# A change to a kernel

A Trainium2 kernel in raw Bass. Each change is traced through the code before it is run; then its result is given, and at the end why.

## The inputs

From the reference program:

~~~python
D_MODEL = 1024
BATCH = 1
SEQ = 512
DEPTH = 1
GMLP_WIDTH = 512
GMLP_GROUPS = 4
GMLP_GROUP_DIM = GMLP_WIDTH // GMLP_GROUPS
CHUNK = 128
ATTN_PATTERNS = ((128, 1), (512, 4), (2048, 16))
N_ATTN_GROUPS = len(ATTN_PATTERNS)
HEADS_PER_GROUP = 4
HEAD_DIM = 128
ATTN_GROUP_WIDTH = HEADS_PER_GROUP * HEAD_DIM
ATTN_WIDTH = N_ATTN_GROUPS * ATTN_GROUP_WIDTH
ROPE_DIM = HEAD_DIM // 4
ROPE_THETA = 500000.0
N_BRANCHES = 2
D_FF = 4 * D_MODEL
D_IN = 2 * GMLP_WIDTH + 3 * ATTN_WIDTH + N_BRANCHES * D_MODEL
NORM_EPS = 1e-6
MASK_VALUE = -1e30
DEPTH_2 = 2
CHUNK_2 = 64
N_MIXERS = 4
N_A = len(range(0, DEPTH_2, N_MIXERS))
N_B = len(range(1, DEPTH_2, N_MIXERS))
N_C = len(range(2, DEPTH_2, N_MIXERS))
N_D = len(range(3, DEPTH_2, N_MIXERS))
EPS = 1e-6
Q_BLOCK = 128
MLA_HEADS = 16
MLA_NOPE = 64
MLA_ROPE = 32
MLA_QK = MLA_NOPE + MLA_ROPE
MLA_V = 64
MLA_Q_RANK = 384
MLA_KV_RANK = 256
ROPE_BASE = 10000.0
ML_HEADS = 4
ML_QK = D_MODEL // 8
ML_V = D_MODEL // 4
def setup_inputs(seed=0):
    out = dict(first_inputs(seed))
    for name, value in second_inputs(seed + 1).items():
        if name != "x":
            out[name + "_2"] = value
    return out
def setup_inputs(seed=0):
    import zlib
    import numpy as np
    out = dict(_drawn_inputs(seed))
    spreads = {}
    factors = {'b_gate': 8.0,
     'ln_v_bias': 4.227,
     'norm_mix_2': 4.472,
     'norm_ffn_2': 3.105,
     'mla_q_norm_2': 8.0,
     'mla_kv_norm_2': 8.0,
     'mla_q_gain_2': 8.0,
     'mla_k_gain_2': 8.0,
     'mlstm_head_norm_2': 8.0}
    for name, (base, spread) in spreads.items():
        noise = np.random.default_rng([zlib.crc32(name.encode()), seed]).standard_normal(out[name].shape)
        drawn = base * np.exp(spread * noise) if base else spread * noise
        out[name] = __import__('jax').numpy.asarray(drawn.astype(out[name].dtype))
    for name, factor in factors.items():
        out[name] = (out[name] * factor).astype(out[name].dtype)
    return out
~~~

## The kernel

This version passes the check below. Parts that the changes do not touch are left out, as marked.

~~~python
from contextlib import ExitStack
import concourse.bass as bass
from concourse import mybir
P = 128
S = 512
D = 1024
NT = S // P
KD = D // P
UC = 2048
GW = 512
NG = 3
NH = 4
DH = 128
FF = 4 * D
FCH = 512
NF = FF // FCH
MH, MQK, MNOPE, MROPE, MV = 16, 96, 64, 32, 64
QR, KVR = 384, 256
LH, LQK, LV = 4, 128, 256
# ... lines 20 to 31 left out
MUL, ADD, SUB, MAXOP, MINOP, BYP = ALU.mult, ALU.add, ALU.subtract, ALU.max, ALU.min, ALU.bypass
class Count:
    def __init__(self, handle):
        self.sem, self.base = handle, 0
    def at(self, n):
        return self.base + n
# ... lines 38 to 43 left out
class Unit:
    def __init__(self, pieces, groups, cols, held):
        self.pieces, self.groups, self.cols, self.held = pieces, groups, cols, held
def mm3(pe, out, ah, al, bh, bl, start, stop):
    pe.matmul(out, ah, bh, start=start, stop=False)
    pe.matmul(out, ah, bl, start=False, stop=False)
    return pe.matmul(out, al, bh, start=False, stop=stop)
def plan_units(A):
# ... lines 52 to 54 left out
    def add(groups, *views, side=False, held=0):
        off, pieces, total = 0, [], sum(v.shape[1] * v.shape[2] for v in views)
        for v in views:
            k, n = v.shape[1], v.shape[2]
            pieces.append((off, k, n, v, total // k if side else n))
            off += n if side else k * n
        assert total <= UC
        units.append(Unit(pieces, groups, total, held))
    at = {}
# ... lines 64 to 70 stand in the diff
    at["att"] = len(units)
    for h in range(NH):
        for g in range(NG):
            c = (g * NH + h) * DH
            add(2, w_in[:, :, qc + c:qc + c + DH], w_in[:, :, kc + c:kc + c + DH])
        cs = [vc + (g * NH + h) * DH for g in range(NG)]
        for i in range(2):
            add((3, 2)[i], *(w_in[:, 4 * i:4 * i + 4, c:c + DH] for c in cs), side=True)
    at["gates"] = len(units)
    gc = 2 * GW + 3 * NG * NH * DH
    for j in range(2):
        for b in range(2):
            for d in range(2):
                c = gc + b * D + 512 * j + 256 * d
                add(2, w_in[:, :, c:c + 256])
        add(4, kpn(A["w_branch_a"][0])[:, :, 512 * j:512 * j + 512])
        add(4, kpn(A["w_branch_b"][0])[:, :, 512 * j:512 * j + 512])
    def square(name, w):
        at[name] = len(units)
        for j in range(4):
            add(4, kpn(w)[:, 4 * (j % 2):4 * (j % 2) + 4, 512 * (j // 2):512 * (j // 2) + 512], held=2 if j == 2 else 0)
    def ffn(name, up, down):
        at[name] = len(units)
        u, d = kpn(up), down.rearrange("(i k p) n -> i p k n", p=P, k=FCH // P)
        for i in range(NF):
            for c in range(2):
                add(2, u[:, :, FCH * i + 256 * c:FCH * i + 256 * c + 256])
            for c in range(2):
                add(4, d[i][:, :, 512 * c:512 * c + 512], held=2 if i == NF - 1 and c == 0 else 0)
# ... lines 100 to 103 left out
    for i in range(2):
        add(4, dq[:, 4 * i:4 * i + 4, :], dkv[:, 4 * i:4 * i + 4, 256:288], side=True, held=0 if i else 2)
# ... lines 106 to 123 left out
    for _ in range(2):
        add(0, kpn(A["w_in"][0])[:, 0:1, 0:128])
    return units, at
def build(nc, A, out, stop_after=99):
    with ExitStack() as ctx:
        def sb(name, shape, dt=F32):
            return ctx.enter_context(nc.sbuf_tensor(name, shape, dt))
        def count(name):
            return Count(ctx.enter_context(nc.semaphore(name)))
        units, at = plan_units(A)
        ld_total, groups_total, release, per = [], [], [], [0, 0]
        g = 0
        for u, un in enumerate(units):
# ... lines 137 to 140 left out
            release.append(g + un.held)
        RAW = sb("raw_weights", [P, 2, UC])
        WH = sb("weights_hi", [P, 2, UC], F32R)
        WL = sb("weights_lo", [P, 2, UC], F32R)
        NTH = sb("norm_T_hi", [P, KD, S], F32R)
        NTL = sb("norm_T_lo", [P, KD, S], F32R)
        AH = sb("act_T_hi", [P, 8, S], F32R)
        AL = sb("act_T_lo", [P, 8, S], F32R)
        X = sb("residual", [P, NT, D])
        IDENT = sb("ident", [P, P])
# ... lines 151 to 154 left out
        SM = sb("small", [P, 512])
# ... lines 156 to 158 left out
        NACOL = SM[:, 416:432].rearrange("p (t h) -> p t h", t=NT)
        PS = ctx.enter_context(nc.psum_tensor("psum", [P, 8, 512], F32))
        KEYROWS = sb("key_rows", [P, 1024])
        EPSC = SM[:, 162:163]
# ... lines 163 to 166 left out
        C_MISC, NCOL = 9, 9 * KD + QR // P + KVR // P
        def col(which, k):
            return COLS[:, which, k:k + 1]
        w_ld = [ctx.enter_context(nc.semaphore(f"weights_landed{i}")) for i in range(2)]
        w_hi = ctx.enter_context(nc.semaphore("weights_hi_made"))
        w_lo = ctx.enter_context(nc.semaphore("weights_lo_made"))
        gemm = ctx.enter_context(nc.semaphore("gemm_groups_done"))
        gcol = ctx.enter_context(nc.semaphore("gain_columns_landed"))
        param = count("params_landed")
# ... lines 176 to 187 left out
        v1 = count("vector_step")
# ... lines 189 to 208 left out
        n_s0 = count("norm_first_squares")
        n_s1 = count("norm_last_squares")
        n_m0 = count("norm_first_means")
        n_rt = count("norm_roots")
        n_rs = count("norm_rstd")
        n_xn = count("norm_scaled")
        n_tp = count("norm_transposed")
        n_th = count("norm_hi")
        n_tl = count("norm_lo")
# ... lines 218 to 229 left out
        n_xl = count("norm_last_scaled")
        drained = count("heads_gated")
        cleared = count("constants_set")
        n_sv = count("norm_squares_beside")
# ... lines 234 to 242 left out
        id_ld = count("identity_landed")
        cols_ld = count("gain_rows_landed")
        pre_ld = count("first_gain_rows_landed")
        x1_ld = count("second_tile_landed")
        first_ld = count("first_rows_landed")
        first_hi = count("first_rows_hi")
        first_lo = count("first_rows_lo")
        def load_unit(sp, u):
            if u >= 2:
                sp.wait_ge(w_lo, u - 1)
# ... lines 253 to 258 left out
        def split_hi(act, u):
            act.wait_ge(w_ld[u % 2], ld_total[u])
            if u >= 2:
                act.wait_ge(gemm, release[u - 2])
            c = units[u].cols
            act.activation(WH[:, u % 2, 0:c], RAW[:, u % 2, 0:c], ACT.Copy).then_inc(w_hi, 1)
        def split_lo(dve, u):
            dve.wait_ge(w_hi, u + 1)
            c = units[u].cols
            dve.tensor_tensor(WL[:, u % 2, 0:c], RAW[:, u % 2, 0:c],
                              WH[:, u % 2, 0:c].bitcast(F32), SUB).then_inc(w_lo, 1)
# ... lines 270 to 274 left out
        def group_T(pe, u, off, step, kt, bank, srch, srcl, k0=0, width=S, ready=None):
            for k in range(kt):
                if ready:
                    ready(pe, k)
                w = slice(off + k * step, off + k * step + P)
                mm = mm3(pe, PS[:, bank, 0:width], WH[:, u % 2, w], WL[:, u % 2, w],
                         srch[:, k0 + k, :], srcl[:, k0 + k, :], k == 0, k == kt - 1)
            return mm.then_inc(gemm, 1)
        def group_N(pe, u, off, step, n, kt, out_ap, t, srch, srcl, k0=0, ready=None):
            for k in range(kt):
                if ready:
                    ready(pe, k)
                w = slice(off + k * step, off + k * step + n)
                tt = slice(t * P, t * P + P)
                mm = mm3(pe, out_ap, srch[:, k0 + k, tt], srcl[:, k0 + k, tt],
                         WH[:, u % 2, w], WL[:, u % 2, w], k == 0, k == kt - 1)
            return mm.then_inc(gemm, 1)
# ... lines 292 to 296 left out
            return x.rearrange("p (r i) -> p r i", r=NT)
        def in_order(x):
            return x.rearrange("p (i r) -> p r i", r=NT)
        def norm_halves(which, banks_a, banks_b, part, whole=False, apart=False, behind=False):
            XN = SCR[:, 0:NT * D].rearrange("p (t d) -> p t d", t=NT)
# ... lines 302 to 309 stand in the diff
            class Steps:
                @staticmethod
                def first_sum(act, t):
                    act.activation(part(XN, 0, t), part(X, 0, t), ACT.Square, accum_out=s0[:, t:t + 1]).then_inc(s0c.sem, 1)
                @staticmethod
                def last_sum(act, t):
                    if whole:
                        act.activation(XN[:, t, :], X[:, t, :], ACT.Square, accum_out=s1[:, t:t + 1]).then_inc(s1c.sem, 1)
                    else:
                        act.activation(part(XN, 1, t), part(X, 1, t), ACT.Square, accum_out=s1[:, t:t + 1]).then_inc(s1c.sem, 1)
                        act.wait_ge(m0c.sem, m0c.at(t // 2 + 1))
                    act.wait_ge(s1c.sem, s1c.at(t + 1))
                    act.activation(root[:, t:t + 1], s1[:, t:t + 1], ACT.Sqrt, scale=1.0 / D,
                                   bias=EPSC if whole else m0[:, t:t + 1]).then_inc(rtc.sem, 1)
                @staticmethod
                def row_sum(act, t):
                    act.activation(XN[:, t, :], X[:, t, :], ACT.Square, accum_out=s1[:, t:t + 1]).then_inc(s1c.sem, 1)
                @staticmethod
                def row_roots(act):
                    act.wait_ge(m0c.sem, m0c.at(1))
                    act.activation(root, m0, ACT.Sqrt).then_inc(rtc.sem, 1)
                @staticmethod
                def row_means(dve):
                    dve.wait_ge(s1c.sem, s1c.at(NT))
                    dve.tensor_scalar(m0, s1, 1.0 / D, EPS, MUL, ADD).then_inc(m0c.sem, 1)
                    dve.wait_ge(m0c.sem, m0c.at(1))
                    dve.tensor_scalar(s0, m0, EPS, None, MUL).then_inc(m0c.sem, 1)
                @staticmethod
                def row_factors(dve):
# ... lines 339 to 374 stand in the diff
                    act.wait_ge(rsc.sem, rsc.at(2))
                    act.activation(XN[:, 3, :], X[:, 3, :], ACT.Copy, scale=rstd[:, 3:4]).then_inc(xlc.sem, 1)
                @staticmethod
                def turned(pe, h):
                    if behind:
                        pe.wait_ge(updated.sem, updated.at(2 * h + 2))
                    else:
                        pe.wait_ge(xnc.sem, xnc.at(3 if whole and h else 2 * h + 2))
                        if whole and h:
                            pe.wait_ge(xlc.sem, xlc.at(1))
                    for b, bank in enumerate((banks_a, banks_b)[h]):
                        for q in range(4):
# ... lines 387 to 392 stand in the diff
                    for b, bank in enumerate((banks_a, banks_b)[h]):
                        act.wait_ge(tpc.sem, tpc.at(4 * h + b + 1))
                        for q in range(2):
                            k = 2 * b + q
                            act.activation(NTH[:, k, half], PS[:, bank, 2 * q * P:2 * q * P + 2 * P], ACT.Copy,
                                           scale=col(which, k)).then_inc(thc.sem, 1)
                @staticmethod
                def hi_banks(act, h, bs):
                    half = slice(2 * h * P, 2 * h * P + 2 * P)
                    for b in bs:
                        bank = (banks_a, banks_b)[h][b]
                        act.wait_ge(tpc.sem, tpc.at(4 * h + b + 1))
                        for q in range(2):
                            k = 2 * b + q
                            act.activation(NTH[:, k, half], PS[:, bank, 2 * q * P:2 * q * P + 2 * P], ACT.Copy,
                                           scale=col(which, k)).then_inc(thc.sem, 1)
                @staticmethod
                def lo_banks(dve, h, bs):
                    half = slice(2 * h * P, 2 * h * P + 2 * P)
                    for b in bs:
                        bank = (banks_a, banks_b)[h][b]
                        dve.wait_ge(thc.sem, thc.at(KD * h + 2 * b + 2))
                        for q in range(2):
                            k = 2 * b + q
# ... lines 417 to 422 stand in the diff
                        dve.wait_ge(thc.sem, thc.at(KD * h + 2 * b + 2))
                        for q in range(2):
# ... lines 425 to 430 stand in the diff
                        if k % 2 == 0:
                            pe.wait_ge(tlc.sem, tlc.at(KD * h + k + 2))
                    return wait
            Steps.eps, Steps.factor, Steps.means_made, Steps.factor_made = s0, rstd, m0c, rsc
            return Steps
        def halves(x, b, t):
            return x[:, t, 512 * b:512 * b + 512]
        def gmlp(block):
# ... lines 439 to 446 left out
            BS = SCR[:, 9728:10240].rearrange("p (g s) -> p g s", g=4)
            VR = SCR[:, 10240:12288].rearrange("p (t e) -> p t e", t=NT)
            LG, LB = SCR[:, 14592:15104], SCR[:, 15104:15616]
            WS = SCR[:, 15616:16128].rearrange("p (g s) -> p g s", g=4)
            st = SM[:, 32:32 + 6 * NT].rearrange("p (t s) -> p t s", t=NT)
# ... lines 452 to 468 stand in the diff
                               (8 * C_N0, A["norm_mix_2"][0]), (8 * C_F0, A["norm_ffn_2"][0]),
                               (8 * C_N1, A["norm_mix_2"][1]), (8 * C_F1, A["norm_ffn_2"][1]),
                               (8 * C_HEAD, A["mlstm_head_norm_2"][0]), (8 * C_MISC, A["mla_q_norm_2"][0]),
                               (8 * C_MISC + 3, A["mla_kv_norm_2"][0]), (8 * C_GATE, A["b_gate"][0])):
                    n = v.shape[0] // P
# ... lines 474 to 476 left out
                sp.dma_start(LG, A["ln_v_gain"][0:1, :].to_broadcast([P, GW])).then_inc(stage_ld.sem, 16)
                sp.dma_start(LB, A["ln_v_bias"][0:1, :].to_broadcast([P, GW])).then_inc(stage_ld.sem, 16)
# ... lines 479 to 495 left out
            def _(pe):
                def gate_part(j, t, ready=None):
                    tt = slice(t * P, t * P + P)
                    for k in range(4):
                        if ready:
                            ready(pe, 4 * j + k)
                        w = slice(k * 512, k * 512 + 512)
# ... lines 503 to 527 stand in the diff
                pe.wait_ge(ev.sem, ev.at(1))
                for g in range(4):
                    mm = pe.transpose(PS[:, 4, g * P:g * P + P], WS[:, g, :], IDENT[:, :])
                mm.then_inc(tp.sem, 1)
                pe.wait_ge(cols_ld.sem, cols_ld.at(10 * 16))
                pe.wait_ge(ev.sem, ev.at(2))
                pe.transpose(PS[:, 5, 0:NCOL], ROWS[0:NCOL, :], IDENT[0:NCOL, 0:NCOL]).then_inc(tp.sem, 1)
                for j in range(2):
                    pe.wait_ge(w_lo, u0 + 2 + j + 1)
                    for c in range(2):
                        group_T(pe, u0 + 2 + j, c * P, 256, KD, 2 * j + c, NTH, NTL)
# ... lines 539 to 541 left out
                for g in range(4):
                    for c in range(NT):
                        mm = pe.matmul(PS[:, (5, 6, 7, 4)[g], c * P:c * P + P], VG[:, c, g * P:g * P + P],
                                       WST[:, g, :], start=True, stop=True)
                    mm.then_inc(tp.sem, 1)
# ... lines 547 to 569 stand in the diff
                def taken(g):
                    act.wait_ge(gemm, 8 + g + 1)
                    act.activation(UT[:, g, :], PS[:, g, :], ACT.Gelu_apprx_tanh).then_inc(ev.sem, 1)
                gated(0)
                gated(1)
# ... lines 575 to 580 left out
                act.activation(root, ve, ACT.Sqrt).then_inc(rt.sem, 1)
# ... lines 582 to 586 left out
                    act.wait_ge(xn.sem, xn.at(g + 1))
                    act.activation(AH[:, g, :], TMP[:, g, :], ACT.Copy).then_inc(th.sem, 1)
            @block.vector
            def _(dve):
                dve.memset(EPSC, EPS)
# ... lines 592 to 613 stand in the diff
                dve.wait_ge(tp.sem, tp.at(2))
                dve.tensor_copy(WST, PS[:, 4, :].rearrange("p (g s) -> p g s", g=4)).then_inc(bcd.sem, 1)
                dve.wait_ge(tp.sem, tp.at(3))
                dve.tensor_copy(COLS[:, C_PRE + 1:, :].rearrange("p a k -> p (a k)")[:, 0:NCOL - KD], PS[:, 5, KD:NCOL]).then_inc(v1.sem, 1)
                split_lo(dve, u0 + 3)
# ... lines 619 to 626 left out
                dve.tensor_scalar(ve, mv[:, :, 1], EPS, None, ADD).then_inc(v1.sem, 1)
                dve.wait_ge(rt.sem, rt.at(1))
                dve.reciprocal(rstd, root).then_inc(v1.sem, 1)
                dve.wait_ge(v1.sem, v1.at(5))
                for t in range(NT):
                    mm = dve.tensor_scalar(VG[:, t, :], VG[:, t, :], mv[:, t, 0:1], rstd[:, t:t + 1], SUB, MUL)
# ... lines 633 to 635 left out
                dve.tensor_tensor(VG, VG, LG.unsqueeze(1).to_broadcast([P, NT, GW]), MUL).then_inc(v1.sem, 1)
                dve.wait_ge(v1.sem, v1.at(7))
                dve.tensor_tensor(VG, VG, LB.unsqueeze(1).to_broadcast([P, NT, GW]), ADD).then_inc(v1.sem, 1)
                split_lo(dve, u0 + 4)
                for g in range(4):
                    dve.wait_ge(tp.sem, tp.at(g + 4))
                    dve.wait_ge(ev.sem, ev.at(4 + g + 1))
                    dve.tensor_tensor(TMP[:, g, :].rearrange("p (r c i) -> p c i r", r=NT, c=NT),
                                      PS[:, (5, 6, 7, 4)[g], :].rearrange("p (c i r) -> p c i r", c=NT, r=NT),
                                      BS[:, g, :].rearrange("p (i r) -> p i r", r=NT).unsqueeze(1).to_broadcast([P, NT, 32, NT]),
                                      ADD).then_inc(a1.sem, 1)
                    dve.wait_ge(a1.sem, a1.at(g + 1))
                    dve.tensor_tensor(TMP[:, g, :], TMP[:, g, :], UT[:, g, :], MUL).then_inc(xn.sem, 1)
                for g in range(4):
                    dve.wait_ge(th.sem, th.at(g + 1))
                    dve.tensor_tensor(AL[:, g, :], TMP[:, g, :], AH[:, g, :].bitcast(F32), SUB).then_inc(tl.sem, 1)
            made, drawn = tl.copy(), ev.copy()
            param.passed(16); x1_ld.passed(16); pre_ld.passed(16); first_ld.passed(16); first_hi.passed(1); first_lo.passed(1); id_ld.passed(16); x_ld.passed(16); cols_ld.passed(160); cleared.passed(1)
# ... lines 654 to 657 left out
        def dilated(block, gated, drawn):
# ... lines 659 to 666 left out
            OS = SCR[:, 10880:10880 + 3 * NT * 132].rearrange("p (b t e) -> p b t e", b=3, t=NT)
# ... lines 668 to 673 left out
            scale = float(DH) ** -0.5
            swap = [(i + 16) % 32 for i in range(32)]
            NFILL = 10
            slots = ((0, 1, 2), (3, 4), (5, 6), (7, 8, 9))
            v_done = (7, 8, 10, 11)
# ... lines 679 to 682 left out
            DATA = slice(2, 2 + P)
            def stat(h):
                return 0 if h % 2 == 0 else 2 + P
            def sent(h):
                return slice(0, 2 + P) if h % 2 == 0 else slice(2, 4 + P)
# ... lines 688 to 691 left out
            def group_of(h, f):
                return gb + 11 * h + (f + 1 if f < 6 else v_done[f - 6])
# ... lines 694 to 725 left out
            def _(pe, joined=joined.copy(), tl=tl.copy()):
                def fill(h, f):
                    n, u = NFILL * h + f, u0 + 5 * h + unit_of(f)
                    if f % 2 == 0 or f > 5:
                        pe.wait_ge(w_lo, u + 1)
                    if f < 6:
# ... lines 732 to 735 left out
                        group_T(pe, u, (f % 2) * KD * P, P, KD, n % 2, NTH, NTL)
                        return
                    half = f % 2
                    for t in (f - 6 - half, f - 6 - half + 1):
                        m, tt = NFILL * h + 6 + t, slice(t * P, t * P + P)
                        if half == 0:
                            pe.wait_ge(ev.sem, ev.at(m - 1))
                        for k in range(4):
                            w = slice(k * 384, k * 384 + 384)
                            mm = mm3(pe, PS[:, m % 2, 0:384], NTH[:, 4 * half + k, tt], NTL[:, 4 * half + k, tt],
                                     WH[:, u % 2, w], WL[:, u % 2, w], half == k == 0, half == 1 and k == 3)
                        if half or t == 3:
                            mm.then_inc(gemm, 1)
# ... lines 749 to 759 left out
                def turn(h, t):
# ... lines 761 to 764 left out
                    for n2 in range(4):
                        mm = pe.transpose(PS[:, 3, n2 * P:n2 * P + P], SB[:, n2 * P:n2 * P + P], IDENT[:, :])
# ... lines 767 to 791 left out
                def last_group(t, k0, k1):
                    u, bank = ug + t // 2, (NFILL * NH + t) % 2
# ... lines 794 to 796 left out
                    if k1 == KD:
                        mm.then_inc(gemm, 1)
                for f in range(NFILL):
                    fill(0, f)
                for h in range(NH):
                    more = h + 1 < NH
                    for t in range(NT):
# ... lines 804 to 806 left out
                        else:
                            pe.wait_ge(w_lo, ug + t // 2 + 1)
# ... lines 809 to 822 left out
            def _(act):
                def evac(h, f):
# ... lines 825 to 827 left out
                    if f < 6:
                        act.wait_ge(gemm, group_of(h, f))
# ... lines 830 to 833 left out
                    elif f % 2:
                        if h == 0:
                            act.wait_ge(gated.sem, gated.at(4))
                        for t in (f - 7, f - 6):
                            act.wait_ge(gemm, group_of(h, 6 + t))
# ... lines 839 to 847 left out
                for h in range(NH):
                    more = h + 1 < NH
                    for t in range(NT):
                        i = NT * h + t
                        act.wait_ge(smx.sem, smx.at(i + 1))
                        for b, w in enumerate((slice(0, 256), slice(256, 512))):
                            mm = act.activation(SB[:, w], SB[:, w], ACT.Exp, bias=OS[:, b, t, stat(h):stat(h) + 1], scale=scale,
                                                accum_out=OS[:, b, t, stat(h) + 1:stat(h) + 2])
# ... lines 856 to 871 left out
                        else:
                            act.wait_ge(gemm, gb + 11 * NH + t + 1)
# ... lines 874 to 880 left out
            def _(dve):
                def behind(h, f):
# ... lines 883 to 895 left out
                    dve.tensor_tensor(z, z, R1, ADD).then_inc(ropes.sem, 1)
                    dve.wait_ge(ropes.sem, ropes.at(r + 1))
                def store(h):
                    dve.wait_ge(th.sem, th.at(h + 1))
                    dve.tensor_tensor(AL[:, 4 + h, :], PS[:, turn_bank(h), :], AH[:, 4 + h, :].bitcast(F32), SUB).then_inc(tl.sem, 1)
                def weighed(h):
# ... lines 902 to 904 left out
                    dve.tensor_tensor(EX, low.unsqueeze(1).to_broadcast([P, 2, NT]), OS[:, 1:3, :, stat(h)], SUB).then_inc(expo.sem, 1)
# ... lines 906 to 908 left out
                    dve.tensor_tensor(den, WT[:, 0, :], WT[:, 1, :], ADD).then_inc(joined.sem, 1)
                    dve.wait_ge(joined.sem, joined.at(7 * h + 3))
                    dve.reciprocal(rden, den).then_inc(joined.sem, 1)
                    dve.wait_ge(joined.sem, joined.at(7 * h + 4))
                    dve.tensor_tensor(EX, EX, rden.unsqueeze(1).to_broadcast([P, 2, NT]), MUL).then_inc(joined.sem, 1)
                def join(h):
# ... lines 915 to 918 left out
                    dve.tensor_tensor(ON, OS[:, 1, :, DATA], OS[:, 2, :, DATA], ADD).then_inc(joined.sem, 1)
# ... lines 920 to 922 left out
                for h in range(NH):
                    more = h + 1 < NH
                    for t in range(NT):
                        i = NT * h + t
                        dve.wait_ge(sc.sem, sc.at(i + 1))
                        for c, m0 in enumerate(((2 * P, 0, 0, 4 * P)[t], 6 * P)):
                            w = slice(2 * c * P, 2 * c * P + 2 * P)
                            dve.tensor_tensor_reduce(SB[:, w], PS[:, 2, w], MASK[:, m0:m0 + 2 * P],
                                                     1.0, -3.0e38, ADD, MAXOP, mx[:, c:c + 1]).then_inc(smk.sem, 1)
                        dve.wait_ge(smk.sem, smk.at(2 * (i + 1)))
                        dve.tensor_scalar(OS[:, 0:2, t, stat(h)], mx, -scale, None, MUL).then_inc(smx.sem, 1)
# ... lines 934 to 964 left out
        def gates(block, last_head, gated, attended):
# ... lines 966 to 973 left out
            def _(pe):
                n = 4
                for j in range(2):
                    for q in range(0 if j else 2, 4):
                        u = u0 + 6 * j + q
                        pe.wait_ge(w_lo, u + 1)
# ... lines 980 to 992 left out
                    for b in range(2):
                        u = u0 + 6 * j + 4 + b
                        pe.wait_ge(w_lo, u + 1)
# ... lines 996 to 1002 left out
            def _(act):
                act.wait_ge(ev.sem, ev.at(0))
                for j in range(2):
                    for q in range(4):
# ... lines 1007 to 1009 left out
                        for c in range(2):
                            n = 16 * j + 2 * q + c
                            act.wait_ge(gemm, gb + n + 1)
# ... lines 1013 to 1015 left out
                            act.activation(SG[:, 2 if b else j, d, :], SG[:, 0, d, :] if early else PS[:, n % 8, :], ACT.Sigmoid,
                                           bias=col(C_GATE + b, 4 * j + d)).then_inc(ev.sem, 1)
                    split_hi(act, u0 + 6 * j + 5)
                    split_hi(act, u0 + 6 * j + 6)
                act.wait_ge(gemm, gb + 24)
                for k in range(KD):
                    act.wait_ge(v1.sem, v1.at(8 + k + 1 if k < 4 else 16 + 2 * (k - 4) + 2))
                    act.activation(NTH[:, k, :], SG[:, k // 4, k % 4, :], ACT.Copy).then_inc(th.sem, 1)
# ... lines 1024 to 1026 left out
            def _(dve):
                def gated(j, b, c):
                    dve.wait_ge(gemm, gb + 16 * j + 8 + 4 * b + c + 1)
# ... lines 1030 to 1032 left out
                def merged(j, c):
                    dve.tensor_tensor(SG[:, j, c, :], SG[:, j, c, :], SG[:, 2, c, :], ADD).then_inc(v1.sem, 1)
                def lo(k):
                    dve.wait_ge(th.sem, th.at(k + 1))
                    dve.tensor_tensor(NTL[:, k, :], SG[:, k // 4, k % 4, :], NTH[:, k, :].bitcast(F32), SUB).then_inc(tl.sem, 1)
# ... lines 1038 to 1061 left out
            def ready(pe, k):
                pe.wait_ge(made.sem, made.at(k + 1))
# ... lines 1064 to 1071 left out
        def out_product(block, name, gain, banks, nxt, srch, srcl, ready, early, freed, ahead=0):
# ... lines 1073 to 1084 left out
            def _(sp):
                if gain is not None:
                    sp.dma_start(G, gain.to_broadcast([P, D])).then_inc(stage_ld.sem, 16)
# ... lines 1088 to 1090 left out
            def _(pe):
                rows = list(range(KD + 1))
                def part(j, t, k0, k1):
                    tt = slice(t * P, t * P + P)
# ... lines 1095 to 1101 left out
                    if k1 % 4 == 0:
                        mm.then_inc(gemm, 1)
                for step in early:
# ... lines 1105 to 1108 left out
                    pe.wait_ge(w_lo, u0 + j + 1)
# ... lines 1110 to 1113 left out
                pe.wait_ge(w_lo, u0 + 3)
# ... lines 1115 to 1117 left out
                pe.wait_ge(w_lo, u0 + 4)
# ... lines 1119 to 1130 left out
            def _(act):
                def squared(b, t):
                    act.wait_ge(gemm, done[b][t])
                    act.activation(halves(JUNK, b, t), psum(b, t), ACT.Square,
                                   accum_out=(p0, p1)[b][:, t:t + 1]).then_inc((q0, q1)[b].sem, 1)
                def rooted(t):
                    act.wait_ge(q1.sem, q1.at(t + 1))
                    act.wait_ge(qm.sem, qm.at(t // 2 + 1))
                    act.activation(proot[:, t:t + 1], p1[:, t:t + 1], ACT.Sqrt, scale=1.0 / D,
                                   bias=pm[:, t:t + 1]).then_inc(qr.sem, 1)
# ... lines 1141 to 1172 left out
            def _(dve):
# ... lines 1174 to 1176 left out
                def mean(h):
                    dve.tensor_scalar(pm[:, 2 * h:2 * h + 2], p0[:, 2 * h:2 * h + 2], 1.0 / D, EPS, MUL, ADD).then_inc(qm.sem, 1)
                def updated(h):
                    dve.wait_ge(qr.sem, qr.at(2 * h + 2))
                    dve.reciprocal(prstd[:, 2 * h:2 * h + 2], proot[:, 2 * h:2 * h + 2]).then_inc(qs.sem, 1)
# ... lines 1182 to 1185 left out
                def add(b, t):
                    dve.wait_ge(gemm, done[b][t])
                    x = halves(X, b, t)
                    dve.tensor_tensor(x, psum(b, t), x, ADD).then_inc(res.sem, 1)
# ... lines 1190 to 1229 left out
        def ffn(block, name, up, down, gain, up_banks, banks, norm, came, nxt, whole_in, last=False):
# ... lines 1231 to 1285 left out
            def _(pe):
                def up_half(d, c, h, k0=0, k1=KD):
                    u, half = u0 + d, slice(2 * h * P, 2 * h * P + 2 * P)
# ... lines 1289 to 1301 left out
                def down_part(i, d, t, fs, bank):
                    u, tt = u0 + 2 + d, slice(t * P, t * P + P)
# ... lines 1304 to 1355 left out
            def hi(act, i, d):
                u = u0 + d + 1
                act.wait_ge(w_ld[u % 2], i * 32 + ld_total[u])
                act.wait_ge(gemm, i * per_step + release[u - 2])
                act.activation(WH[:, u % 2, :], RAW[:, u % 2, :], ACT.Copy).then_inc(w_hi, 1)
            @block.scalar
            def _(act):
# ... lines 1363 to 1406 left out
                def squared(b, t):
                    act.wait_ge(acc.sem, acc.at(8 * (NF - 1) + added[b][t]))
                    act.activation(halves(JUNK, b, t), halves(ACC, b, t), ACT.Square,
                                   accum_out=(q_s0, q_s1)[b][:, t:t + 1]).then_inc((q0, q1)[b].sem, 1)
                def rooted(t):
                    act.wait_ge(q1.sem, q1.at(t + 1))
                    act.wait_ge(qm.sem, qm.at(t // 2 + 1))
                    act.activation(q_root[:, t:t + 1], q_s1[:, t:t + 1], ACT.Sqrt, scale=1.0 / D,
                                   bias=q_m0[:, t:t + 1]).then_inc(qr.sem, 1)
# ... lines 1416 to 1443 left out
            def lo(dve, i, d):
                u = u0 + d + 1
                dve.wait_ge(w_hi, i * 4 + (u + 1))
                dve.tensor_tensor(WL[:, u % 2, :], RAW[:, u % 2, :], WH[:, u % 2, :].bitcast(F32),
                                  SUB).then_inc(w_lo, 1)
# ... lines 1449 to 1485 left out
                def add(b, t):
                    dve.wait_ge(gemm, done[b][t])
                    z = halves(ACC, b, t)
                    dve.tensor_tensor(z, PS[:, (banks, up_banks)[b][t], :], z, ADD).then_inc((res if gain is None else acc).sem, 1)
# ... lines 1490 to 1557 left out
        def mla_down(block, norm, came, banks, banks2):
# ... lines 1559 to 1565 left out
            s0, s1, m0, root, rstd = (SM[:, 472 + 8 * i:480 + 8 * i] for i in range(5))
# ... lines 1567 to 1580 left out
            def _(pe):
                def rows(i, t, ready=None):
                    tt = slice(t * P, t * P + P)
# ... lines 1584 to 1612 left out
            def _(act):
# ... lines 1614 to 1625 left out
                for t in range(NT):
                    act.wait_ge(gemm, cq_done[t])
                    act.activation(JUNK[:, 384 * t:384 * t + 384], PS[:, banks[t], 0:QR], ACT.Square,
                                   accum_out=s0[:, t:t + 1]).then_inc(sq.sem, 1)
# ... lines 1630 to 1673 left out
        def mla(block, CKV, banks):
# ... lines 1675 to 1693 left out
            ssum, mean, root, rstd = (SM[:, i * 32:i * 32 + 32] for i in range(4))
# ... lines 1695 to 1698 left out
            scale = float(MQK) ** -0.5
# ... lines 1700 to 1724 left out
            emptied, turned = [], []
# ... lines 1726 to 1731 left out
            def bank(m):
# ... lines 1733 to 1739 left out
            def _(pe, ev=ev.copy(), tl=tl.copy(), pex=pex.copy(), a1=a1.copy(), pte=pte.copy(), ond=ond.copy(), fs=fs.copy(), ropes=ropes.copy()):
# ... lines 1741 to 1813 left out
                for n in range(MH):
                    behind, between, before, gemms = jobs_at(n)
# ... lines 1816 to 1835 left out
            def _(act):
# ... lines 1837 to 1867 left out
                def exps(n):
                    for i, t in enumerate(ORDER):
# ... lines 1870 to 1872 left out
                        act.activation(SB[:, off[t]:off[t] + w], SB[:, off[t]:off[t] + w], ACT.Exp,
                                       bias=nms[:, n % 2, t:t + 1], scale=qs[:, n // 4 % 2, t, n % 4:n % 4 + 1]).then_inc(pex.sem, 1)
# ... lines 1875 to 1877 left out
                for k in range(2):
                    act.wait_ge(tp.sem, ckv_turned.at(k + 1))
                    act.activation(in_place(AH[:, 3 + k, :]), by_tile(PS[:, banks[k], :]), ACT.Copy,
                                   scale=col(C_MISC, 3 + k)).then_inc(th.sem, 1)
# ... lines 1882 to 1984 left out
                def normed(n):
                    dve.wait_ge(pvd.sem, pvd.at(n + 1))
                    out = PS[:, 6, 0:NT * MV1].rearrange("p (t e) -> p t e", t=NT)
                    dve.reciprocal(rden[:, n % 2, :], out[:, :, MV:MV1].rearrange("p t e -> p (t e)")).then_inc(rcp.sem, 1)
                    dve.wait_ge(rcp.sem, rcp.at(n + 1))
                    dve.tensor_tensor(ON[:, :, n % 2 * MV:n % 2 * MV + MV], out[:, :, 0:MV],
                                      rden[:, n % 2, :].unsqueeze(2).to_broadcast([P, NT, MV]), MUL).then_inc(ond.sem, 1)
# ... lines 1992 to 2343 left out
                def lo(h, f):
                    split_lo(dve, u0 + 3 * h + f // 2 + 1)
# ... lines 2346 to 2493 left out
    apart = key - i
# ... lines 2495 to 2508 left out
        return (np.arange(S, dtype=np.float32)[:, None] * inv[None, :]).astype(np.float64)
# ... lines 2510 to 2545 left out
~~~

## The check

Each version is built for the chip and then run in the instruction-level simulator with its race detector on. The run must end, and the outputs must be finite and agree with the reference within bounds. A version can fail by a data race, a semaphore race, a deadlock, NaN or inf, wrong values, a read of memory that it has not written, or a refusal by the build. The simulator fills memory that was never written with NaN and refuses most reads of bytes that still belong to an earlier tile.

## Change 1, to the kernel above

~~~diff
--- before.py
+++ after.py
@@ -64,7 +64,7 @@
     w_in = kpn(A["w_in"][0])
     at["gmlp"] = len(units)
     for j in range(2):
-        add(4, w_in[:, 4 * j:4 * j + 4, GW:2 * GW], held=0 if j else 2)
+        add(4, w_in[:, 4 * j:4 * j + 4, GW:2 * GW])
     for j in range(2):
         add(2, w_in[:, :, 256 * j:256 * j + 256])
     qc, kc, vc = 2 * GW, 2 * GW + NG * NH * DH, 2 * GW + 2 * NG * NH * DH
@@ -302,8 +302,8 @@
             s0, s1, m0, root, rstd = (SM[:, 432 + i * NT:436 + i * NT] for i in range(5))
             marks = {}
             updated = resid.copy()
-            for c, n in ((n_s0, 0 if whole or apart or behind else NT), (n_s1, 3 if apart else NT), (n_sv, 1 if apart else 0), (n_m0, 2 if behind else 0 if whole or apart else 2),
-                         (n_rt, 1 if behind else 3 if apart else NT), (n_rs, 1 if behind else 3 if apart else 2), (n_xn, 0 if behind else 3 if whole else NT), (n_xl, 1 if whole else 0), (n_tp, 8), (n_th, 2 * KD), (n_tl, 2 * KD)):
+            for c, n in ((n_s0, 0 if whole or apart or behind else NT), (n_s1, 2 if apart else NT), (n_sv, 2 if apart else 0), (n_m0, 2 if behind else 0 if whole or apart else 2),
+                         (n_rt, 1 if behind else 2 if apart else NT), (n_rs, 1 if behind else 2), (n_xn, 0 if behind else 3 if whole or apart else NT), (n_xl, 1 if whole or apart else 0), (n_tp, 8), (n_th, 2 * KD), (n_tl, 2 * KD)):
                 marks[c] = c.copy()
                 c.passed(n)
             s0c, s1c, svc, m0c, rtc, rsc, xnc, xlc, tpc, thc, tlc = (marks[c] for c in (n_s0, n_s1, n_sv, n_m0, n_rt, n_rs, n_xn, n_xl, n_tp, n_th, n_tl))
@@ -339,36 +339,27 @@
                     dve.wait_ge(rtc.sem, rtc.at(1))
                     dve.reciprocal(rstd, root).then_inc(rsc.sem, 1)
                 @staticmethod
-                def tile_sum(act, t):
+                def pair_sum(act, h):
+                    t = 2 * h
                     act.activation(XN[:, t, :], X[:, t, :], ACT.Square, accum_out=s1[:, t:t + 1]).then_inc(s1c.sem, 1)
-                    act.wait_ge(s1c.sem, s1c.at(t + 1))
-                    act.activation(root[:, t:t + 1], s1[:, t:t + 1], ACT.Sqrt, scale=1.0 / D, bias=EPSC).then_inc(rtc.sem, 1)
+                    act.wait_ge(s1c.sem, s1c.at(h + 1))
+                    act.wait_ge(svc.sem, svc.at(h + 1))
+                    act.activation(root[:, t:t + 2], s1[:, t:t + 2], ACT.Sqrt, scale=1.0 / D, bias=EPSC).then_inc(rtc.sem, 1)
                 @staticmethod
-                def tile_normed(dve, t):
-                    dve.wait_ge(rtc.sem, rtc.at(t + 1))
-                    dve.reciprocal(rstd[:, t:t + 1], root[:, t:t + 1]).then_inc(rsc.sem, 1)
-                    dve.wait_ge(rsc.sem, rsc.at(t + 1))
-                    dve.tensor_scalar(XN[:, t, :], X[:, t, :], rstd[:, t:t + 1], None, MUL).then_inc(xnc.sem, 1)
-                @staticmethod
-                def pair_sum(act):
-                    act.activation(XN[:, 2, :], X[:, 2, :], ACT.Square, accum_out=s1[:, 2:3]).then_inc(s1c.sem, 1)
-                    act.wait_ge(s1c.sem, s1c.at(3))
-                    act.wait_ge(svc.sem, svc.at(1))
-                    act.activation(root[:, 2:4], s1[:, 2:4], ACT.Sqrt, scale=1.0 / D, bias=EPSC).then_inc(rtc.sem, 1)
-                @staticmethod
-                def pair_sum_beside(dve):
-                    dve.tensor_tensor_reduce(XN[:, 3, :], X[:, 3, :], X[:, 3, :], 1.0, 0.0, MUL, ADD, s1[:, 3:4]).then_inc(svc.sem, 1)
+                def pair_sum_beside(dve, h):
+                    t = 2 * h + 1
+                    dve.tensor_tensor_reduce(XN[:, t, :], X[:, t, :], X[:, t, :], 1.0, 0.0, MUL, ADD, s1[:, t:t + 1]).then_inc(svc.sem, 1)
                 @staticmethod
                 def first_mean(dve, h):
                     dve.wait_ge(s0c.sem, s0c.at(2 * h + 2))
                     dve.tensor_scalar(m0[:, 2 * h:2 * h + 2], s0[:, 2 * h:2 * h + 2], 1.0 / D, EPS, MUL, ADD).then_inc(m0c.sem, 1)
                 @staticmethod
                 def normed(dve, h):
-                    dve.wait_ge(rtc.sem, rtc.at(3 if apart else 2 * h + 2))
+                    dve.wait_ge(rtc.sem, rtc.at(h + 1 if apart else 2 * h + 2))
                     dve.reciprocal(rstd[:, 2 * h:2 * h + 2], root[:, 2 * h:2 * h + 2]).then_inc(rsc.sem, 1)
-                    dve.wait_ge(rsc.sem, rsc.at(3 if apart else h + 1))
+                    dve.wait_ge(rsc.sem, rsc.at(h + 1))
                     for t in (2 * h, 2 * h + 1):
-                        if not (whole and t == 3):
+                        if not ((whole or apart) and t == 3):
                             dve.tensor_scalar(XN[:, t, :], X[:, t, :], rstd[:, t:t + 1], None, MUL).then_inc(xnc.sem, 1)
                 @staticmethod
                 def normed_last(act):
@@ -387,6 +378,22 @@
                             k, t = 2 * b + q // 2, 2 * h + q % 2
                             mm = pe.transpose(PS[:, bank, q * P:q * P + P], (X if behind else XN)[:, t, k * P:k * P + P], IDENT[:, :])
                         mm.then_inc(tpc.sem, 1)
+                @staticmethod
+                def turned_banks(pe, h, bs):
+                    for t in (2 * h, 2 * h + 1):
+                        if t < 3:
+                            pe.wait_ge(xnc.sem, xnc.at(t + 1))
+                        else:
+                            pe.wait_ge(xlc.sem, xlc.at(1))
+                        for b in bs:
+                            bank = (banks_a, banks_b)[h][b]
+                            if h:
+                                pe.wait_ge(tlc.sem, tlc.at(2 * b + 2))
+                            for k in (2 * b, 2 * b + 1):
+                                o = ((k % 2) * 2 + t % 2) * P
+                                mm = pe.transpose(PS[:, bank, o:o + P], XN[:, t, k * P:k * P + P], IDENT[:, :])
+                            if t % 2:
+                                mm.then_inc(tpc.sem, 1)
                 @staticmethod
                 def hi(act, h):
                     half = slice(2 * h * P, 2 * h * P + 2 * P)
@@ -417,6 +424,12 @@
                             dve.scalar_tensor_tensor(NTL[:, k, half], PS[:, bank, 2 * q * P:2 * q * P + 2 * P], col(which, k),
                                                      NTH[:, k, half].bitcast(F32), MUL, SUB).then_inc(tlc.sem, 1)
                 @staticmethod
+                def lo_k(dve, h, k):
+                    half, bank = slice(2 * h * P, 2 * h * P + 2 * P), (banks_a, banks_b)[h][k // 2]
+                    dve.wait_ge(thc.sem, thc.at(KD * h + k + 1))
+                    dve.scalar_tensor_tensor(NTL[:, k, half], PS[:, bank, 2 * (k % 2) * P:2 * (k % 2) * P + 2 * P], col(which, k),
+                                             NTH[:, k, half].bitcast(F32), MUL, SUB).then_inc(tlc.sem, 1)
+                @staticmethod
                 def lo(dve, h):
                     half = slice(2 * h * P, 2 * h * P + 2 * P)
                     for b, bank in enumerate((banks_a, banks_b)[h]):
@@ -425,6 +438,11 @@
                             k = 2 * b + q
                             dve.scalar_tensor_tensor(NTL[:, k, half], PS[:, bank, 2 * q * P:2 * q * P + 2 * P], col(which, k),
                                                      NTH[:, k, half].bitcast(F32), MUL, SUB).then_inc(tlc.sem, 1)
+                @staticmethod
+                def ready_each(h):
+                    def wait(pe, k):
+                        pe.wait_ge(tlc.sem, tlc.at(KD * h + k + 1))
+                    return wait
                 @staticmethod
                 def ready(h):
                     def wait(pe, k):
@@ -452,17 +470,18 @@
             mv = SM[:, 64:64 + 2 * NT].rearrange("p (t s) -> p t s", t=NT)
             ve, root, rstd = (SM[:, 80 + 4 * i:84 + 4 * i] for i in range(3))
             norm = norm_halves(C_PRE, (0, 1, 2, 3), (0, 1, 2, 3), halves, apart=True)
-            v_done = (3, 4, 7, 8)
+            v_done = (5, 6, 7, 8)
             xv = A["x"][0].rearrange("(p t) d -> p t d", t=NT)
             @block.sync
             def _(sp):
                 sp.dma_start(X[:, 0, :], xv[:, 0, :]).then_inc(param.sem, 16)
                 sp.dma_start(X[:, 1, :], xv[:, 1, :]).then_inc(x1_ld.sem, 16)
-                sp.dma_start(IDENT[:, :], A["c_ident"]).then_inc(id_ld.sem, 16)
                 w0 = units[0].pieces[0][3]
                 raw0 = RAW[:, 0, :].rearrange("p (k n) -> p k n", k=4)
                 sp.dma_start(raw0[:, 0:2, :], w0[:, 0:2, :]).then_inc(first_ld.sem, 16)
+                sp.wait_ge(param.sem, param.at(16))
                 sp.dma_start(raw0[:, 2:4, :], w0[:, 2:4, :]).then_inc(w_ld[0], 16)
+                sp.wait_ge(x1_ld.sem, x1_ld.at(16))
                 sp.dma_start(X[:, 2:4, :], xv[:, 2:4, :]).then_inc(x_ld.sem, 16)
                 load_unit(sp, 1)
                 for row, v in ((8 * C_PRE, A["norm_mix_pre"][0]), (8 * C_MLP, A["norm_mlp_pre"][0]),
@@ -503,25 +522,35 @@
                         mm = mm3(pe, PS[:, 4 + t, :], NTH[:, 4 * j + k, tt], NTL[:, 4 * j + k, tt],
                                  WH[:, (u0 + j) % 2, w], WL[:, (u0 + j) % 2, w], j == k == 0, j == 1 and k == 3)
                     mm.then_inc(gemm, 1)
-                def first_rows(pe, k):
-                    norm.ready(0)(pe, k)
-                    if k == 0:
-                        pe.wait_ge(first_lo.sem, first_lo.at(1))
-                    if k == 2:
-                        pe.wait_ge(w_lo, u0 + 1)
+                def first_part(t, k):
+                    tt, w = slice(t * P, t * P + P), slice(k * 512, k * 512 + 512)
+                    return mm3(pe, PS[:, 4 + t, :], NTH[:, k, tt], NTL[:, k, tt],
+                               WH[:, u0 % 2, w], WL[:, u0 % 2, w], k == 0, False)
                 pe.wait_ge(pre_ld.sem, pre_ld.at(16))
                 pe.wait_ge(id_ld.sem, id_ld.at(16))
                 pe.transpose(PS[:, 7, 0:KD], PRE[0:KD, :], IDENT[0:KD, 0:KD]).then_inc(tp.sem, 1)
-                norm.turned(pe, 0)
-                pe.wait_ge(v1.sem, v1.at(1))
-                gate_part(0, 0, first_rows)
-                gate_part(0, 1)
-                norm.turned(pe, 1)
+                norm.turned_banks(pe, 0, range(4))
+                pe.wait_ge(first_lo.sem, first_lo.at(1))
+                for k in range(2):
+                    norm.ready_each(0)(pe, k)
+                    first_part(0, k)
+                for k in range(2):
+                    first_part(1, k)
+                pe.wait_ge(w_lo, u0 + 1)
+                for k in range(2, 4):
+                    norm.ready_each(0)(pe, k)
+                    mm = first_part(0, k)
+                mm.then_inc(gemm, 1)
+                for k in range(2, 4):
+                    mm = first_part(1, k)
+                mm.then_inc(gemm, 1)
+                norm.turned_banks(pe, 1, range(2))
+                gate_part(0, 2, norm.ready_each(1))
+                norm.turned_banks(pe, 1, range(2, 4))
+                gate_part(0, 3)
                 pe.wait_ge(w_lo, u0 + 2)
                 gate_part(1, 0, norm.ready(0))
                 gate_part(1, 1)
-                gate_part(0, 2, norm.ready(1))
-                gate_part(0, 3)
                 gate_part(1, 2, norm.ready(1))
                 gate_part(1, 3)
                 pe.wait_ge(stage_ld.sem, stage_ld.at(64))
@@ -547,23 +576,25 @@
             @block.scalar
             def _(act):
                 act.dma_start(PRE[:, :], A["norm_mix_pre"][0].rearrange("(k p) -> k p", p=P)).then_inc(pre_ld.sem, 16)
+                act.dma_start(IDENT[:, :], A["c_ident"]).then_inc(id_ld.sem, 16)
                 act.wait_ge(cleared.sem, cleared.at(1))
                 act.activation(SM[:, 163:164], EPSC, ACT.Sqrt)
                 act.wait_ge(param.sem, param.at(16))
-                norm.tile_sum(act, 0)
-                act.wait_ge(x1_ld.sem, x1_ld.at(16))
-                norm.tile_sum(act, 1)
+                norm.pair_sum(act, 0)
                 act.wait_ge(first_ld.sem, first_ld.at(16))
                 act.activation(WH[:, 0, 0:UC // 2], RAW[:, 0, 0:UC // 2], ACT.Copy).then_inc(first_hi.sem, 1)
                 act.wait_ge(v1.sem, v1.at(1))
-                norm.hi_banks(act, 0, (0, 1))
+                norm.hi_banks(act, 0, (0,))
                 act.wait_ge(w_ld[0], ld_total[0])
                 act.activation(WH[:, 0, UC // 2:UC], RAW[:, 0, UC // 2:UC], ACT.Copy).then_inc(w_hi, 1)
-                norm.hi_banks(act, 0, (2, 3))
+                norm.hi_banks(act, 0, (1, 2))
                 act.wait_ge(x_ld.sem, x_ld.at(16))
-                norm.pair_sum(act)
+                norm.pair_sum(act, 1)
+                norm.hi_banks(act, 0, (3,))
+                norm.normed_last(act)
+                norm.hi_banks(act, 1, (0, 1))
                 split_hi(act, u0 + 1)
-                norm.hi(act, 1)
+                norm.hi_banks(act, 1, (2, 3))
                 def gated(t):
                     act.wait_ge(gemm, v_done[t])
                     act.activation(VR[:, t, :], PS[:, 4 + t, :], ACT.Gelu_apprx_tanh).then_inc(ev.sem, 1)
@@ -592,22 +623,29 @@
                 dve.memset(WFH[:, :, :].bitcast(F32), 0.0)
                 dve.memset(WFL[:, :, :].bitcast(F32), 0.0)
                 dve.memset(GC, 1.0).then_inc(cleared.sem, 1)
-                norm.tile_normed(dve, 0)
-                norm.tile_normed(dve, 1)
+                dve.wait_ge(x1_ld.sem, x1_ld.at(16))
+                norm.pair_sum_beside(dve, 0)
+                norm.normed(dve, 0)
                 dve.wait_ge(tp.sem, tp.at(1))
                 dve.tensor_copy(COLS[:, C_PRE, :], PS[:, 7, 0:KD]).then_inc(v1.sem, 1)
                 dve.wait_ge(first_hi.sem, first_hi.at(1))
                 dve.tensor_tensor(WL[:, 0, 0:UC // 2], RAW[:, 0, 0:UC // 2], WH[:, 0, 0:UC // 2].bitcast(F32), SUB).then_inc(first_lo.sem, 1)
                 dve.wait_ge(v1.sem, v1.at(1))
-                norm.lo_banks(dve, 0, (0, 1))
+                norm.lo_k(dve, 0, 0)
+                norm.lo_k(dve, 0, 1)
                 dve.wait_ge(w_hi, 1)
                 dve.tensor_tensor(WL[:, 0, UC // 2:UC], RAW[:, 0, UC // 2:UC], WH[:, 0, UC // 2:UC].bitcast(F32), SUB).then_inc(w_lo, 1)
+                norm.lo_k(dve, 0, 2)
+                norm.lo_k(dve, 0, 3)
                 dve.wait_ge(x_ld.sem, x_ld.at(16))
-                norm.pair_sum_beside(dve)
-                norm.lo_banks(dve, 0, (2, 3))
+                norm.pair_sum_beside(dve, 1)
+                norm.lo_k(dve, 0, 4)
                 norm.normed(dve, 1)
+                for k in range(5, KD):
+                    norm.lo_k(dve, 0, k)
+                norm.lo_banks(dve, 1, (0, 1))
                 split_lo(dve, u0 + 1)
-                norm.lo(dve, 1)
+                norm.lo_banks(dve, 1, (2, 3))
                 dve.wait_ge(c_cast.sem, c_cast.at(32))
                 dve.tensor_copy(MASK[:, :], MRAW).then_inc(smk.sem, 1)
                 split_lo(dve, u0 + 2)
~~~

### Trace

1. The diff by hunk.
- `plan_units`: unit 0 loses `held=2`, which changes `release[0]`.
- Counts for `apart`: `n_s1` 2, `n_sv` 2, `n_rt` 2, `n_rs` 2, `n_xn` 3, `n_xl` 1.
- Steps: `tile_sum` and `tile_normed` go. `pair_sum` and `pair_sum_beside` take `h`. `normed` waits for `h + 1` and skips tile 3.
- New helpers: `turned_banks` (banks 0 to 3, `tpc`), `lo_k` (`NTL`, `tlc`) and `ready_each`.
- `gmlp`: `v_done` becomes (5, 6, 7, 8). The identity DMA moves to ACT, and SP gains waits on `param` and `x1_ld`.
- PE: `first_part` on banks 4 and 5. The unit 0 groups for tiles 2 and 3 now precede unit 1, and `pe.wait_ge(v1.sem, v1.at(1))` goes.
- ACT and DVE: the norm and weight splits are interleaved anew.

2. Counts on the `apart` path.
- `pair_sum` runs for h = 0, 1, so `s1c` and `rtc` each get 2. `pair_sum_beside` runs twice, so `svc` gets 2.
- `normed(0)` gives one `rsc` and two `xnc`. `normed(1)` gives one `rsc` and one `xnc`, since t = 3 is skipped. Totals are 2 and 3. `normed_last` gives `xlc` 1.
- `turned_banks` increments per bank only at odd t: 4 for h = 0, then 2 + 2, making 8.
- `hi_banks` on ACT for h = 0 covers banks 0, then 1 and 2, then 3; for h = 1 it covers (0, 1) and (2, 3). That is 16 `thc`.
- `lo_k` runs for 0, 1, 2, 3, 4, then 5 to 7, making 8; the two `lo_banks` calls add 8, so `tlc` is 16.
Every `passed` figure matches, so later norms start from true bases.

3. GEMM numbering. The increments come in the order (j, t) = (0,0), (0,1), (0,2), (0,3), (1,0), (1,1), (1,2), (1,3), numbered 1 to 8. Bank 4 is finished by (1,0) at 5, bank 5 at 6, bank 6 at 7 and bank 7 at 8, which is `v_done`. Is unit 0 released too early? `release.append(g + un.held)` gives 4 once its four groups are counted, and group 4 is the last reader of `WH[:, 0]`. `split_hi` of unit 2 waits for `gemm` 4, and `split_lo` of unit 2 follows it through `w_hi`. The missing `held` agrees with the new order.

4. First sums. ACT waits for `param` 16, squares X tile 0 into `s1[:, 0:1]` and waits for `s1c` 1 and `svc` 1. DVE waits for `x1_ld` 16 and reduces tile 1 into `s1[:, 1:2]`. ACT lost its own `x1_ld` wait, but here it reads no X tile 1, only `s1`, behind `svc`. DVE reads X tile 0 in `normed(0)` after `rtc` 1, which ACT raises after its `param` wait. EPSC is covered by `cleared`.

5. Scratch XN. ACT writes tile 0 and DVE tile 1 as square outputs. `normed(0)` rewrites both after `rtc` 1, which follows `s1c` 1 and `svc` 1. For h = 1, ACT writes tile 2 and DVE tile 3; `normed(1)` rewrites tile 2 after `rtc` 2. ACT rewrites tile 3 in `normed_last` after `rsc` 2, itself behind `rtc` 2 and so behind `svc` 2. Both engines wait for `x_ld` first. All overlaps are ordered by semaphores.

6. `turned_banks(pe, 0, range(4))`. For t = 0 it waits for `xnc` 1 and puts k = 0, 1 of bank 0 at offsets 0 and 256. For t = 1 (`xnc` 2) the offsets are 128 and 384. The old form had q = 2(k % 2) + t % 2, so the layout is the same. Does the later transpose spoil the earlier columns? The Trainium skill states that clearing a bank's written bits does not touch its data, and the transposes fill disjoint columns. ACT reads bank b only after `tpc` b + 1, when both tiles are there.

7. Bank reuse for h = 1. Bank 0 waits for `tlc` 2, bank 1 for 4, bank 2 for 6 and bank 3 for 8. `lo_k(k)` waits for `thc` k + 1, so `tlc` 2b + 2 implies that both ACT reads and both DVE reads of the bank are over. That closes the collision question. Tile 2 needs `xnc` 3 and tile 3 needs `xlc` 1; the `t < 3` branch picks correctly.

8. The removed `v1` wait. DVE copies `PS[:, 7, 0:KD]` into COLS and raises `v1` 1. Bank 7 is next written by `gate_part(0, 3)`. Could PE get there first? `ready_each(0)(pe, 0)` needs `tlc` 1, and DVE runs `dve.wait_ge(v1.sem, v1.at(1))` before `lo_k(0, 0)`. The copy is therefore complete before any `tlc`. The order holds without the removed line, and ACT keeps its own `v1` wait before reading gains.

9. `first_part` operands. k = 0, 1 read columns 0:1024 of WH and WL, made before `first_lo` 1; k = 2, 3 wait for `w_lo` 1. NTH and NTL at k are covered by `ready_each(0)`; tile 1 lies in the same half of 256 columns. The start flag is k == 0 only, once in bank 4 and once in bank 5. No other start touches them before `gate_part(1, 0)` and `(1, 1)` add with start False. `mm` is the k = 3 product at each increment.

10. Tiles 2 and 3. `gate_part(0, 2, norm.ready_each(1))` waits for `tlc` 9 to 12, produced by `lo_banks(dve, 1, (0, 1))`. `gate_part(0, 3)` uses the same k. The unit 1 groups wait for `w_lo` 2; `ready(0)` gives `tlc` 6 and 8, and `ready(1)` gives 14 and 16. All four k of each group are covered.

11. Deadlock walk.
- PE's first transpose needs `pre_ld` and `id_ld`, both issued by ACT before any wait.
- ACT hi bank 0 needs `tpc` 1 and `v1` 1. DVE `lo_k` 0 and 1 need `thc` 2. ACT raises `w_hi` 1 next, DVE raises `w_lo` 1, and ACT makes banks 1 and 2 (`thc` 6).
- DVE `lo_k` 2 and 3 run, then the second sum. ACT `pair_sum(1)` meets `svc` 2. DVE `lo_k` 4 needs `thc` 5, and `normed(1)` needs `rtc` 2. ACT makes bank 3, and `normed_last` needs `rsc` 2, raised by then.
- PE turns banks 0 and 1 of half 1; ACT makes `thc` 12, DVE makes `tlc` 12, and PE runs group 3 and turns banks 2 and 3.
- ACT `split_hi(1)` waits only for its load; DVE `split_lo(1)` needs `w_hi` 2. Then `thc` 16 and `tlc` 16 follow.
No cycle appears.

12. DMA side. SP's new waits depend only on loads already issued. `w_ld[0]` still gets 16 from the second piece, and ACT waited for `first_ld` separately. Each of the early loads on `param`, `x1_ld`, `first_ld`, `w_ld[0]`, `x_ld`, `pre_ld` and `id_ld` keeps its own semaphore. The reload of RAW slot 0 waits for `w_lo` 1, after both halves were subtracted.

13. Operands. `lo_k` repeats the form of `lo_banks`: one PSUM tensor, one SBUF tensor and a pointer scalar. The square sum on DVE is SBUF only and mathematically equal to the former one on ACT. The left-out SP lines and SCR views of `gmlp` are not shown, and nothing here rests on them.

14. Weighing. No fault was found. The riskiest new access is the write of bank 7 without the `v1` wait, closed by `dve.wait_ge(v1.sem, v1.at(1))` ahead of `lo_k`; next is the reuse of banks 0 to 3, closed by `tlc.at(2 * b + 2)`. The version is expected to pass.

Verdict before the run: it passes the check (chance of passing: 91 in 100).

### Result

The version failed with a data race.

~~~text
PsumBankConflict: PSUM bank conflict (core 0): DVE READ(psum) and the earlier Activation READ(psum) both use PSUM bank 0, partitions 0-31, and nothing orders them: the earlier instruction is Activation instruction #8 and engine DVE is only synchronized with Activation instructions through #7.
Prior Instruction I-418 : ACT Activation out=[dt.float32r@norm_T_hi_set+512:[[4096, 128], [1, 256]]] in=[dt.float32@psum_set+256:[[4096, 128], [1, 256]], 0, dt.float32@gain_columns_set+1:[[80, 128], [1, 1]], 0] func=ActivationFunctionType.Copy  update:S[norm_hi]++1
Current Instruction I-505 : DVE TensorScalarPtr wait:S[norm_hi]>=1 out=[dt.float32r@norm_T_lo_set:[[4096, 128], [1, 256]]] in=[dt.float32@psum_set:[[4096, 128], [1, 256]], dt.float32@gain_columns_set:[[80, 128], [1, 1]], dt.float32@norm_T_hi_set:[[4096, 128], [1, 256]]] op0=AluOpType.mult reverse0=False op1=AluOpType.subtract reverse1=False apply_transpose=False is_tensor_scalar_addr=False is_scalar_tensor_tensor=True is_tensor_tensor_scan=False negate_second_output=False  update:S[norm_lo]++1
~~~

## Trying a fix

The message pairs two reads of PSUM bank 0. I-418 is ACT's `hi_banks` for k = 1 (`psum_set+256`, gain column 1), its instruction #8. I-505 is DVE's `lo_k(dve, 0, 0)`, at `psum_set`; its wait, `norm_hi` >= 1, covers ACT only through #7, the k = 0 copy. The new line `dve.wait_ge(thc.sem, thc.at(KD * h + k + 1))` sets it off: for even k, ACT still has the odd k to read from bank `k // 2`. Disjoint columns do not help, for the Trainium skill (PSUM) counts read against read in one bank and quadrant as a collision. Banks 1, 2 and 3 have the same slip at k = 2, 4, 6. DVE must wait for both ACT reads of its bank, as `lo_banks` does. Mending `lo_k` itself covers all its calls.

~~~diff
--- before.py
+++ after.py
@@ -427,5 +427,5 @@
                 def lo_k(dve, h, k):
                     half, bank = slice(2 * h * P, 2 * h * P + 2 * P), (banks_a, banks_b)[h][k // 2]
-                    dve.wait_ge(thc.sem, thc.at(KD * h + k + 1))
+                    dve.wait_ge(thc.sem, thc.at(KD * h + 2 * (k // 2) + 2))
                     dve.scalar_tensor_tensor(NTL[:, k, half], PS[:, bank, 2 * (k % 2) * P:2 * (k % 2) * P + 2 * P], col(which, k),
                                              NTH[:, k, half].bitcast(F32), MUL, SUB).then_inc(tlc.sem, 1)
~~~

For half 0 the waits become 2, 2, 4, 4, 6, 6, 8, 8, so both ACT reads of a bank precede either DVE read. No increment count changes. ACT reaches `thc` 6 before `pair_sum(1)`, and 8 needs only `svc` 2, which DVE raises before `lo_k` 4, so no cycle arises. `ready_each` may stay: the matmuls read SBUF and write banks 4 to 7. The remaining risk is a second fault behind the first, perhaps resting on left-out lines. Chance of passing: 90 in 100.

The patched version passed the check.

The run confirms that a `thc` wait for the whole bank clears the check; the patched version was not run on a chip. This cures the fault. DVE gives up its even-k read beside ACT's odd-k read, but `lo_k` keeps one `tlc` increment per k. The wait could instead stand before the `lo_k` calls. The forecast's "8 needs only `svc` 2" is too narrow: ACT also waits for `x_ld`, `s1c` 2 and `tpc` 4.

## Why change 1 failed

The deciding rule is on the Trainium skill's PSUM page: two different engines must not access one bank and 32-partition quadrant at the same time, whatever columns they touch and even when both only read. Before the change, `lo_banks` protected these lines, waiting once for both k of a bank.

A chip would be exposed too: the page reports error 1004 and mostly wrong data for overlapping reads. Whether this pair would overlap on a chip depends on timing, and no chip run shows it; what is certain is that nothing orders the two reads.

The trace in hindsight. Step 7 went wrong. It used "`lo_k(k)` waits for `thc` k + 1" only to show that PE may reuse a bank once `tlc` reaches 2b + 2, then wrote "That closes the collision question." It never tested ACT's reads against DVE's.

Step 11 wrote "DVE `lo_k` 0 and 1 need `thc` 2". That holds for the pair and is enough for a deadlock walk, but it hides that `lo_k` 0 could start at 1. The step also recorded that `lo_k` 4 needs `thc` 5 without asking what ACT does on its way to 6, a read of the same bank 2.

Step 13 said that `lo_k` repeats the form of `lo_banks`. The operands do, but the wait did not: `lo_banks` has `dve.wait_ge(thc.sem, thc.at(KD * h + 2 * b + 2))`. Setting the two waits side by side would have shown the fault, and the patched version makes them agree.

To carry over. When a per-bank wait is split into finer per-slice waits, list each engine's accesses to the PSUM bank after the new count is raised. Another engine's read of different columns in the same bank and quadrant still has to be ordered, even against a read.
